# A change to a kernel

A Trainium2 kernel in raw Bass. Each change is traced through the code before it is run; then its result is given, and at the end why.

## The inputs

From the reference program:

~~~python
D_MODEL = 2048
BATCH = 1
SEQ = 2048
DEPTH = 1
CHUNK = 64
MEM_TOKENS = 256
MIX_WIDTH = D_MODEL
A_HEAD_DIM = 64
A_WIDTH = MIX_WIDTH // 2
A_HEADS = A_WIDTH // A_HEAD_DIM
A_KV_HEADS = max(1, A_HEADS // 8)
A_GROUP = A_HEADS // A_KV_HEADS
A_KV_WIDTH = A_KV_HEADS * A_HEAD_DIM
WINDOW = 128
WINDOW_CHUNKS = WINDOW // CHUNK
A_KEYS = WINDOW_CHUNKS * CHUNK
CONV_WIDTH = MIX_WIDTH // 4
CONV_TAPS = 3
MEM_HEADS = 4
MEM_WIDTH = MIX_WIDTH - A_WIDTH - CONV_WIDTH
MEM_HEAD_DIM = MEM_WIDTH // MEM_HEADS
N_BUCKETS = 32
MAX_DISTANCE = WINDOW
EPS = 1e-6
SPLIT_SIZES = (A_WIDTH, A_KV_WIDTH, A_KV_WIDTH, A_WIDTH,
               CONV_WIDTH, CONV_WIDTH, CONV_WIDTH, CONV_WIDTH,
               MEM_WIDTH, MEM_WIDTH)
IN_WIDTH = sum(SPLIT_SIZES)
kernel_name = "hymba_style_swa_sink_shortconv_memxattn_layer"
_drawn_inputs = setup_inputs
def setup_inputs(seed: int = 0) -> dict:
    key = jax.random.key(seed)
    ks = jax.random.split(key, 16)
    f32 = jnp.float32
    x = jax.random.normal(ks[0], (BATCH, SEQ, D_MODEL), f32)
    mem = jax.random.normal(ks[1], (BATCH, MEM_TOKENS, D_MODEL), f32)
    ln_gain = 1.0 + 0.02 * jax.random.normal(ks[2], (DEPTH, D_MODEL), f32)
    w_in = jax.random.normal(ks[3], (DEPTH, D_MODEL, IN_WIDTH), f32) * D_MODEL ** -0.5
    q_norm_a = 1.0 + 0.02 * jax.random.normal(ks[4], (DEPTH, A_HEAD_DIM), f32)
    k_norm_a = 1.0 + 0.02 * jax.random.normal(ks[5], (DEPTH, A_HEAD_DIM), f32)
    sinks = 0.5 * jax.random.normal(ks[6], (DEPTH, A_HEADS), f32)
    conv_w = jax.random.normal(ks[7], (DEPTH, CONV_TAPS, CONV_WIDTH), f32) * CONV_TAPS ** -0.5
    mem_ln_gain = 1.0 + 0.02 * jax.random.normal(ks[8], (DEPTH, D_MODEL), f32)
    w_mem_kv = jax.random.normal(ks[9], (DEPTH, D_MODEL, 2 * MEM_WIDTH), f32) * D_MODEL ** -0.5
    q_norm_m = 1.0 + 0.02 * jax.random.normal(ks[10], (DEPTH, MEM_HEAD_DIM), f32)
    k_norm_m = 1.0 + 0.02 * jax.random.normal(ks[11], (DEPTH, MEM_HEAD_DIM), f32)
    w_out = jax.random.normal(ks[12], (DEPTH, MIX_WIDTH, D_MODEL), f32) * MIX_WIDTH ** -0.5
    rel_bias = 0.5 * jax.random.normal(ks[13], (N_BUCKETS, A_HEADS), f32)
    return {"x": x, "mem": mem, "ln_gain": ln_gain, "w_in": w_in,
            "q_norm_a": q_norm_a, "k_norm_a": k_norm_a, "sinks": sinks, "conv_w": conv_w,
            "mem_ln_gain": mem_ln_gain, "w_mem_kv": w_mem_kv, "q_norm_m": q_norm_m,
            "k_norm_m": k_norm_m, "w_out": w_out, "rel_bias": rel_bias}
def setup_inputs(seed=0):
    import zlib
    import numpy as np
    out = dict(_drawn_inputs(seed))
    spreads = {}
    factors = {'ln_gain': 4.698,
     'q_norm_a': 57.51,
     'k_norm_a': 49.679,
     'sinks': 8.0,
     'mem_ln_gain': 41.3,
     'q_norm_m': 40.006,
     'k_norm_m': 40.375,
     'rel_bias': 8.0}
    for name, (base, spread) in spreads.items():
        noise = np.random.default_rng([zlib.crc32(name.encode()), seed]).standard_normal(out[name].shape)
        drawn = base * np.exp(spread * noise) if base else spread * noise
        out[name] = __import__('jax').numpy.asarray(drawn.astype(out[name].dtype))
    for name, factor in factors.items():
        out[name] = (out[name] * factor).astype(out[name].dtype)
    return out
~~~

## The kernel

This version passes the check below. Parts that the changes do not touch are left out, as marked.

~~~python
import itertools
import math
from contextlib import ExitStack
import numpy as np
import concourse.bass as bass
from concourse import mybir
F32 = mybir.dt.float32
F32R = mybir.dt.float32r
ALU = mybir.AluOpType
ACT = mybir.ActivationFunctionType
AX = mybir.AxisListType
P = 128
# ... lines 13 to 15 left out
A_HEAD, A_KV = 64, 2
# ... lines 17 to 22 left out
TOK = 512
GROUPS = SEQ // TOK
KT = D // P
TT = TOK // P
CHUNKS = TOK // CHUNK
SLOT = 1024
HALF = SLOT // 2
KV_SLOTS, SB_SLOTS = 4, 8
Q_A, KV_A, G_A, B_C, C_C, X_C, G_C, Q_M, G_M = 0, 1024, 1280, 2304, 2816, 3328, 3840, 4352, 4864
TOKEN_BLOCKS = ("KV", "QA0", "QA1", "QM")
BLOCKS = ["KV", "QA0", "QA1", "QM", "C", "X", "B"]
COLUMN = {"KV": KV_A, "QM": Q_M, "QA0": Q_A, "QA1": Q_A + 512, "C": C_C, "X": X_C, "B": B_C}
GROUP_SLOTS = KV_SLOTS + SB_SLOTS * (len(BLOCKS) - 1)
MEM_SLOTS = 2 * SB_SLOTS
OUT_BASE = MEM_SLOTS + GROUPS * GROUP_SLOTS
USES = len(BLOCKS)
MEM_USES = 2
MEM_DONE = 2
DONE = 3 * USES
# ... lines 42 to 72 left out
for _j, _b in enumerate(BLOCKS):
    _s += KV_SLOTS if _b == "KV" else SB_SLOTS
# ... lines 75 to 100 left out
PAIRS = 8
# ... lines 102 to 148 left out
def program(nc, x, mem, ln_gain, w_in, q_norm_a, k_norm_a, sinks, conv_w, mem_ln_gain, w_mem_kv,
# ... lines 150 to 154 left out
    with ctx:
        def sb(name, shape, dt=F32):
            return ctx.enter_context(nc.sbuf_tensor(name, shape, dt))
        def bank(name, shape):
            return ctx.enter_context(nc.psum_tensor(name, shape, F32))
        def sem(name):
            return ctx.enter_context(nc.semaphore(name))
        mix_at = -(-nc.sbuf_base // 32) * 32
        mix_hi = sb("mix_hi", [P, KT, TOK], F32R)
        mix_lo = sb("mix_lo", [P, KT, TOK], F32R)
        ungated = nc.alloc_sbuf_tensor_at("ungated", [P, KT, TOK], F32, offset=mix_at)
        early = nc.alloc_sbuf_tensor_at("early", [P, KT, TOK], F32, offset=mix_at + KT * TOK * 4)
        xt_at = -(-nc.sbuf_base // 32) * 32
        xt = sb("xt", [P, D])
        vals_at = -(-nc.sbuf_base // 32) * 32
        vals = sb("vals", [P, CHUNKS, A_KV, 2, A_HEAD], F32R)
        h_at = -(-nc.sbuf_base // 32) * 32
        h_hi = sb("h_hi", [P, KT, TOK], F32R)
        h_lo = sb("h_lo", [P, KT, TOK], F32R)
        x_low = nc.alloc_sbuf_tensor_at("x_low", [P, KT, TOK], F32, offset=h_at)
        half_top = nc.alloc_sbuf_tensor_at("half_top", [P, KT, TOK], F32,
# ... lines 176 to 183 stand in the diff
        keys = sb("keys", [P, A_KV, CHUNK + TOK])
        s_sum = nc.alloc_sbuf_tensor_at("s_sum", [P, 2, 512], F32, offset=keys_at)
        bias = sb("bias", [P, 8, KEYS])
        v_carry = sb("v_carry", [P, 2 * P])
        u3_at = -(-nc.sbuf_base // 32) * 32
        mem_k = sb("mem_k", [P, M_HEADS, MEM])
        mem_v_at = -(-nc.sbuf_base // 32) * 32
        mem_v = sb("mem_v", [P, 2, 512])
        p1 = xt[:, :].rearrange("p (t c) -> p t c", t=TT)
        u2 = nc.alloc_sbuf_tensor_at("u2", [P, TT, 512], F32, offset=vals_at)
        u3 = nc.alloc_sbuf_tensor_at("u3", [P, TT, 512], F32, offset=u3_at)
        ring_at = -(-nc.sbuf_base // 32) * 32
        probs = sb("probs", [P, 2, 512])
        squares = nc.alloc_sbuf_tensor_at("squares", [P, D], F32, offset=ring_at)
# ... lines 198 to 201 left out
        a_hi = nc.alloc_sbuf_tensor_at("a_hi", [P, 4, 512], F32R, offset=ring_at)
        a_lo = nc.alloc_sbuf_tensor_at("a_lo", [P, 4, 512], F32R, offset=ring_at + 4 * 512 * 4)
        a_hi_0 = nc.alloc_sbuf_tensor_at("a_hi_0", [P, 4, 512], F32R, offset=stage_at)
        a_lo_0 = nc.alloc_sbuf_tensor_at("a_lo_0", [P, 4, 512], F32R, offset=xt_at)
        ident = sb("ident", [P, P])
        minus_half = sb("minus_half", [P, 16])
        vec_rows = nc.alloc_sbuf_tensor_at("vec_rows", [VECS, P], F32, offset=mem_v_at)
# ... lines 209 to 235 left out
        acc = [bank(f"acc{b}", [P, 512]) for b in range(4)]
# ... lines 237 to 256 left out
        half_used = sem("half_used")
        dense_done = sem("dense_done")
        bank_free = [sem(f"bank_free{b}") for b in range(4)]
# ... lines 260 to 262 left out
        dve_low = sem("dve_low")
        first_in = [sem(f"first_in{i}") for i in range(TT)]
        x_squares = sem("x_squares")
        x_meaned = sem("x_meaned")
        x_scaled = sem("x_scaled")
        x_rstd = sem("x_rstd")
        x_turned = sem("x_turned")
        x_flipped = sem("x_flipped")
        x_hi = sem("x_hi")
        x_free = sem("x_free")
# ... lines 273 to 278 stand in the diff
        q_turned = sem("q_turned")
        q_out = [sem(f"q_out{kind}") for kind in range(3)]
        q_in = [sem(f"q_in{kind}") for kind in range(3)]
        k_squared = sem("k_squared")
        k_summed = sem("k_summed")
        k_meaned = sem("k_meaned")
        k_rstd = sem("k_rstd")
        k_normed = sem("k_normed")
        k_turned = sem("k_turned")
        k_ready = sem("k_ready")
# ... lines 289 to 334 left out
        OUT_DONE = GROUPS * 3 * USES + MEM_DONE
        def lows_of(count):
            return 2 * count - sum(1 for n in DVE_LOWS if n < count)
        def first_low_stands(eng, count):
            eng.wait_ge(lo_ready, lows_of(count) + 1)
        def second_low_stands(eng, count):
            if count in DVE_LOWS:
                eng.wait_ge(dve_low, DVE_LOWS.index(count) + 1)
            else:
                eng.wait_ge(lo_ready, lows_of(count) + 2)
        def product_stands(eng, r, i, t):
            n = r * len(PRODUCTS) + i
            if t < 3:
                eng.wait_ge(dense_done, OUT_DONE + 3 * n + t + 1)
            else:
                eng.wait_ge(half_used, 2 * (OUT_BASE + PRODUCT_SLOTS * (n + 1)))
        def product_banks(r, i):
            one, other = (ps_s, ps_t, ps_z, ps_o), acc
# ... lines 353 to 404 left out
        def out_block(r, token_half, column_half):
            row, col = (r // 4) * 1024 + 512 * token_half, (r % 2) * 1024 + 512 * column_half
            return slice(row, row + 512), slice(col, col + 512)
        def sums_stand(eng, done, b, slots):
            if b < 3:
                eng.wait_ge(dense_done, done + b + 1)
            else:
                eng.wait_ge(half_used, 2 * slots)
# ... lines 413 to 416 left out
        def q_blocks(kind):
            return slice(12, 16) if kind == 2 else slice(4 * kind, 4 * kind + 4)
# ... lines 419 to 422 left out
        def a_query(a, c, p):
            rows = slice(64 * (p // 2), 64 * (p // 2) + 64)
# ... lines 425 to 428 left out
        def h_fetch(eng, group, kq, to, landed):
            eng.dma_start(to.rearrange("p (x y) -> p x y", y=4 * 32),
# ... lines 431 to 452 left out
        def low_load(eng, kq):
            eng.wait_ge(half_used, 2 * OUT_BASE - 16 + 4 * kq + 4)
# ... lines 455 to 471 left out
        def _(sp):
# ... lines 473 to 505 left out
            for i, src in enumerate((q_norm_a, k_norm_a)):
                sp.dma_start(vec_rows[NORMS + i:NORMS + i + 1, :].rearrange("o (h d) -> o h d", h=2),
                             src.unsqueeze(1).broadcast_to([1, 2, A_HEAD])).then_inc(vecs_in, 16)
# ... lines 509 to 537 left out
            for g in range(GROUPS):
                base = g * GROUP_SLOTS + MEM_SLOTS
# ... lines 540 to 583 left out
        def _(pool):
# ... lines 585 to 591 left out
            def low(slot_mod, count):
                for half in range(1 if count in DVE_LOWS else 2):
                    at = 2 * (slot_mod % 2) + half
                    pool.wait_ge(hi_ready, 2 * count + half + 1)
                    nc.gpsimd.tensor_tensor(w_lo[:, at, :],
                                            raw[:, slot_mod, HALF * half:HALF * half + HALF],
                                            w_hi[:, at, :].bitcast(F32),
                                            ALU.subtract).then_inc(lo_ready, 1)
# ... lines 600 to 602 left out
            def query_root(g, kind, part):
                cols = slice(16 * part, 16 * part + 16)
                rsqrt(q_scale[:, cols], q_mean[:, cols], 16, q_meaned, g * 3 + kind + 1, q_rstd)
            def h_low(g, k):
                pool.wait_ge(x_hi, HIGH_QUADS + KT + g * KT + k + 1)
                nc.gpsimd.tensor_tensor(in_32s(h_lo[:, k, :]), x_row(h_buffer(k // 4), k),
                                        in_32s(h_hi[:, k, :].bitcast(F32)),
                                        ALU.subtract).then_inc(x_free, 1)
            def t_sum(g, n, first):
                done = 4 * (SB_SLOTS * g + n)
                b11, b12, b21, b22 = (stage[:, c, :] for c in range(4))
                if first == 0:
                    pool.wait_ge(t_in, 32 * (SB_SLOTS * g + n + 1))
                    nc.gpsimd.tensor_tensor(b11, b12, b11, ALU.subtract).then_inc(t_step, 1)
                    nc.gpsimd.tensor_tensor(b12, b22, b12, ALU.subtract).then_inc(t_step, 1)
                else:
                    pool.wait_ge(t_step, done + 2)
                    nc.gpsimd.tensor_tensor(b22, b22, b11, ALU.subtract).then_inc(t_step, 1)
                    pool.wait_ge(t_step, done + 3)
                    nc.gpsimd.tensor_tensor(b21, b21, b22, ALU.subtract).then_inc(t_step, 1)
# ... lines 623 to 635 left out
            for g in range(GROUPS):
                base = g * GROUP_SLOTS + MEM_SLOTS
# ... lines 638 to 655 left out
            def add_resid(r, to, t, made, loaded):
                pool.wait_ge(sums_read, reads_of(r) + made)
                pool.wait_ge(stage_in, 64 * nth_pair(r) + loaded)
                nc.gpsimd.tensor_tensor(to[:, t, :], to[:, t, :], stage[:, t, :],
                                        ALU.add).then_inc(resid_added, 1)
            def mix(r, block, first, end):
                quarter, rows = gated_rows(r, block)
                gates = {"c11": stage, "c22": u3, "c21": p1, "c12": u2}[block]
                if first == 0:
                    pool.wait_ge(half_in[quarter + 4 * (block[1] == "2")], 16 * (r // 4) + 16)
                for t in range(first, end):
                    pool.wait_ge(silu_ready, 16 * nth_pair(r) + MIXED_COUNT[block] + t + 1)
                    to = rows[:, 4 * quarter + t, :]
                    nc.gpsimd.tensor_tensor(to, gates[:, t, :], to, ALU.mult).then_inc(mixed, 1)
# ... lines 670 to 687 left out
        def _(act):
# ... lines 689 to 694 left out
            for b in (2, 3):
                act.sem_inc(bank_free[b], MEM_USES)
            def high(slot_mod, count, early_slot=False):
                act.wait_ge(raw_in[slot_mod], (count - slot_mod) * 4 + 16)
                for half in range(2):
                    if not early_slot:
                        act.wait_ge(half_used, 2 * (count - 2) + half + 1)
                    nc.scalar.activation(w_hi[:, 2 * (slot_mod % 2) + half, :],
                                         raw[:, slot_mod, HALF * half:HALF * half + HALF],
                                         ACT.Copy).then_inc(hi_ready, 1)
# ... lines 705 to 731 left out
            def x_scale_of(g, n):
                act.wait_ge(x_rstd, 2 + TT + g * TT + n + 1)
                act.wait_ge(x_squares, 2 + TT + g * TT + n + 1)
                nc.scalar.activation(x_bufs[n % 2], x_bufs[n % 2], ACT.Copy,
# ... lines 736 to 747 left out
            def half_load(r, n):
                if r < 2:
                    act.wait_ge(half_used, 2 * OUT_BASE)
# ... lines 751 to 757 left out
            def first_high(k):
                act.wait_ge(x_turned, 8 + k + 1)
                nc.scalar.activation(h_hi[:, k, :], turn_banks[k % 2][:, :], ACT.Copy,
                                     scale=gain[:, k:k + 1]).then_inc(x_hi, 1)
            def mem_high(quad):
                tile, q = quad % 2, quad // 2
                act.wait_ge(x_turned, quad + 1)
                for j in range(4):
                    k = 4 * q + j
                    hi = nc.scalar.activation(mix_hi[:, k, P * tile:P * tile + P],
                                              mem_banks[quad % 4][:, j * P:j * P + P],
                                              ACT.Copy, scale=mem_gain[:, k:k + 1])
                hi.then_inc(x_hi, 1)
            def h_high(g, k):
                act.wait_ge(h_in[k // 4], 16 * g + 16)
                act.wait_ge(half_used, 2 * (MEM_SLOTS + (g + 1) * GROUP_SLOTS - SB_SLOTS) + k + 1)
                nc.scalar.activation(in_32s(h_hi[:, k, :]), x_row(h_buffer(k // 4), k),
                                     ACT.Copy).then_inc(x_hi, 1)
            def rows_store(g, quarter):
                if quarter == 2:
                    for b in range(4):
                        act.wait_ge(bank_free[b], (g + 1) * USES + MEM_USES)
# ... lines 780 to 784 left out
            def t_load(g, n):
                act.wait_ge(k_turned, g + 3)
                act.wait_ge(t_stored, 16 * (SB_SLOTS * g + n))
                for half in range(2):
# ... lines 789 to 792 left out
                    act.dma_start(stage[:, :, :].rearrange("p (h n) c -> p h n c", h=2)[:, :, half, :],
                                  src[:, col:col + 512].rearrange(
                                      "(h k p) c -> k p h c", h=2, p=P)[n]).then_inc(t_in, 16)
            def t_store(g, n):
                act.wait_ge(t_step, 4 * (SB_SLOTS * g + n + 1))
                act.dma_start(w_sums[g, :, P * n:P * n + P, :].rearrange("s p c -> p s c"),
                              stage[:, :, :]).then_inc(t_stored, 16)
            def values_kv(g, slots):
                act.wait_ge(valued, g * UNITS + 1)
                act.wait_ge(t_stored, 16 * SB_SLOTS * g)
                act.wait_ge(k_turned, g + 2)
                nc.scalar.activation(vals[0:64, 0].rearrange("p a b c -> p (a b c)"),
# ... lines 805 to 815 stand in the diff
                    values_kv(g, slots)
                elif name in TOKEN_BLOCKS:
                    rows = early[:, q_blocks(j - 1), :]
                    if name == "QM":
                        act.wait_ge(h_stored, 16 * TT * (g + 1))
                    for t in range(4):
                        sums_stand(act, done, t, slots)
                        nc.scalar.activation(rows[:, t, :], acc[t][:, :],
                                             ACT.Copy).then_inc(bank_free[t], 1)
                elif name == "C":
                    act.wait_ge(x_flipped, (g + 1) * TT + 1)
                    for b in range(4):
                        sums_stand(act, done, b, slots)
                        nc.scalar.activation(ungated[:, 8 + b, :], acc[b][:, :],
                                             ACT.Copy).then_inc(bank_free[b], 1)
            def query_squares(j, name, g):
                if name in TOKEN_BLOCKS and name != "KV":
                    for t in range(4):
                        act.wait_ge(bank_free[t], g * USES + MEM_USES + j + 1)
# ... lines 835 to 837 left out
            def conv_latest_tap(g):
                for b in range(4):
                    act.wait_ge(bank_free[b], g * USES + MEM_USES + 6)
                    nc.scalar.activation(ungated[:, 8 + b, :], early[:, 8 + b, :], ACT.Copy,
# ... lines 842 to 860 left out
            def probs_high(g, u):
# ... lines 862 to 867 left out
                nc.scalar.activation(pt_hi[:, :], probs_t[:, u % 2, :, :].rearrange("p a q -> p (a q)"),
                                     ACT.Copy).then_inc(pt_high, 1)
            def attention_out(g, u):
# ... lines 871 to 873 left out
                if kind == "M":
                    to = ungated[:, 12 + 2 * c:14 + 2 * c, :].rearrange(
                        "p b (t i q) -> p b t i q", t=TT, i=4)[:, :, :, a, :]
                    nc.scalar.activation(to, ps_o[:, 0:256].rearrange("p (h t q) -> p h t q", h=2, t=TT),
                                         ACT.Copy).then_inc(o_ready, 1)
                else:
                    o = ps_o[:, :].rearrange("p (b h e q) -> p h b e q", b=4, h=2, e=2)
                    for h in range(2):
                        cp = nc.scalar.activation(
                            ungated[64 * h:64 * h + 64, 4 * a:4 * a + 4, CHUNK * c:CHUNK * c + CHUNK
                                    ].rearrange("p b (e q) -> p b e q", e=2),
                            o[64:128, h], ACT.Copy)
                    cp.then_inc(o_low, 1)
            act.wait_ge(vecs_turned, 1)
            nc.scalar.activation(vecs[:, 0:KT], ps_o[:, 0:KT], ACT.Copy).then_inc(vecs_ready, 1)
# ... lines 889 to 894 left out
            for s in range(MEM_SLOTS):
                if s == SB_SLOTS - 1:
                    act.wait_ge(x_rstd, 2)
                    for m in range(2):
                        act.wait_ge(half_used, 2 * SB_SLOTS) if m else act.wait_ge(dense_done, 1)
                        nc.scalar.activation(stage[:, 2 + m, :], acc[m][:, :], ACT.Copy,
                                             scale=mem_scale[:, m:m + 1]).then_inc(bank_free[m], 1)
                if s == MEM_SLOTS - 1:
                    for m in range(2):
                        act.wait_ge(half_used, 2 * MEM_SLOTS) if m else act.wait_ge(dense_done, 2)
                        nc.scalar.activation(mem_v[:, m, :], acc[m][:, :], ACT.Copy,
                                             scale=mem_scale[:, m:m + 1]).then_inc(bank_free[m], 1)
                high((s + 2) % 4, s + 2)
                if s == VECS_AT:
                    act.wait_ge(vecs_turned, 2)
                    nc.scalar.activation(vecs[:, KT:VECS], ps_z[:, KT:VECS],
                                         ACT.Copy).then_inc(vecs_ready, 1)
                if s in FIRST_SQUARE_AT:
                    first_square(FIRST_SQUARE_AT[s])
                if s == BIAS_AT:
                    act.wait_ge(bias_mm, 1)
                    nc.scalar.activation(bias_out_rows, ps_o[0:16, 0:REL],
                                         ACT.Copy).then_inc(bias_sb, 1)
# ... lines 918 to 921 left out
            def a_high(j, h):
# ... lines 923 to 940 left out
                if j >= 2:
                    act.wait_ge(half_used, 2 * (OUT_BASE + j - 2) + h + 1)
# ... lines 943 to 946 left out
                nc.scalar.activation(in_32s(a_parts(j, h)[0]), a_source(j, h),
                                     ACT.Copy).then_inc(a_hi_ready, 1)
            for g in range(GROUPS):
                base = g * GROUP_SLOTS + MEM_SLOTS
                last = g == GROUPS - 1
                for s in range(GROUP_SLOTS):
# ... lines 953 to 961 left out
                    if s in LAST_SLOT:
                        evacuate(*LAST_SLOT[s], g, base + s + 1)
                    if s == CONV_FIRST_AT:
                        conv_latest_tap(g)
                    high((s + 2) % 4, base + s + 2)
# ... lines 967 to 995 left out
            def gate_silu(r, block):
                gp = nth_pair(r)
                if block == "c11":
                    if r == 0:
                        act.wait_ge(half_used, 2 * (OUT_BASE + 2))
# ... lines 1001 to 1003 left out
                for t in range(TT):
# ... lines 1005 to 1008 left out
                    else:
                        i = {"c22": 4, "c21": 5, "c12": 6}[block]
                        act.wait_ge(sums_read, reads_of(r) + reads_in(r, i) - 4 + t + 1)
                        to = {"c22": u3, "c21": p1, "c12": u2}[block][:, t, :]
                        nc.scalar.activation(to, to, ACT.Silu).then_inc(silu_ready, 1)
            def rows_of(dram, r, token_half, column_half):
                rows, cols = out_block(r, token_half, column_half)
                return dram[rows, cols].rearrange("(t p) c -> p t c", p=P)
            for j in range(OUT_SLOTS):
# ... lines 1018 to 1024 left out
                if at == PRODUCT_SLOTS:
                    buffer_free(act, r, "c21")
                    for t in range(TT):
                        product_stands(act, r, 0, t)
                        nc.scalar.activation(p1[:, t, :], product_banks(r, 0)[t][:, :],
                                             ACT.Copy).then_inc(p1_kept, 1)
# ... lines 1031 to 1047 left out
                if at == 2:
                    act.wait_ge(mixed, 32 * (r // 4) + 20)
                    act.wait_ge(resid_added, 12 * n)
                    act.dma_start(stage[:, :, :], rows_of(x, r, 0, 1)).then_inc(stage_in, 16)
                if at == 11:
                    act.wait_ge(resid_added, 12 * n + 4)
                    act.dma_start(stage[:, :, :], rows_of(x, r, 0, 0)).then_inc(stage_in, 16)
                if at == 14:
                    act.wait_ge(sums_read, reads_of(r) + 8)
                    act.dma_start(rows_of(out, r, 0, 0), stage[:, :, :]).then_inc(stored["c11"], 16)
                if at == 16:
                    act.wait_ge(stored["c11"], 16 * n + 16)
                    act.dma_start(stage[:, :, :], rows_of(x, r, 1, 1)).then_inc(stage_in, 16)
                if at == 20:
                    act.wait_ge(resid_added, 12 * n + 8)
                    act.dma_start(stage[:, :, :], rows_of(x, r, 1, 0)).then_inc(stage_in, 16)
# ... lines 1064 to 1069 left out
            for t in range(TT):
                act.wait_ge(sums_read, reads_of(PAIRS) - TT + t + 1)
                rows, cols = out_block(PAIRS - 1, 0, 1)
                act.dma_start(out[rows, cols].rearrange("(t p) c -> t p c", p=P)[t], u2[:, t, :]
# ... lines 1074 to 1078 left out
        def _(dve):
# ... lines 1080 to 1085 left out
            def first_mean(tile):
# ... lines 1087 to 1089 left out
                nc.vector.tensor_scalar(x_mean[:, 1:2], x_sq[:, 0:1], 1.0 / D, EPS,
                                        ALU.mult, ALU.add).then_inc(x_meaned, 1)
# ... lines 1092 to 1096 left out
            def first_low(k):
                dve.wait_ge(x_hi, HIGH_QUADS + k + 1)
                nc.vector.scalar_tensor_tensor(
                    out=h_lo[:, k, :], in0=turn_banks[k % 2][:, :], scalar=gain[:, k:k + 1],
                    in1=h_hi[:, k, :].bitcast(F32), op0=ALU.mult,
                    op1=ALU.subtract).then_inc(x_free, 1)
            def mem_low(quad):
# ... lines 1104 to 1108 left out
                for j in range(4):
                    k = 4 * q + j
                    last = nc.vector.scalar_tensor_tensor(
# ... lines 1112 to 1114 left out
                        op0=ALU.mult, op1=ALU.subtract)
# ... lines 1116 to 1125 left out
            def weight_low(count):
                at = 2 * (count % 2) + 1
                dve.wait_ge(hi_ready, 2 * count + 2)
                nc.vector.tensor_tensor(w_lo[:, at, :], raw[:, count % 4, HALF:],
                                        w_hi[:, at, :].bitcast(F32), ALU.subtract).then_inc(dve_low, 1)
            def x_mean_of(g, n):
                dve.wait_ge(x_squares, 2 + TT + g * TT + n + 1)
                nc.vector.tensor_scalar(x_mean[:, 1:2], x_sq[:, 0:1], 1.0 / D, EPS,
                                        ALU.mult, ALU.add).then_inc(x_meaned, 1)
# ... lines 1135 to 1152 left out
            def key_means(rows, sq, width, count, raw_wait):
                raw_wait()
                nc.vector.tensor_tensor(sq, rows, rows, ALU.mult).then_inc(k_squared, 1)
                dve.wait_ge(k_squared, count)
                nc.vector.tensor_reduce(k_sq[:, :], sq.rearrange("p (h d) -> p h d", d=width), AX.X,
                                        ALU.add).then_inc(k_summed, 1)
                dve.wait_ge(k_summed, count)
                nc.vector.tensor_scalar(k_mean[:, :], k_sq[:, :], 1.0 / width, EPS,
                                        ALU.mult, ALU.add).then_inc(k_meaned, 1)
            def key_scale(rows, heads, width, count):
                dve.wait_ge(k_rstd, count)
                r = rows.rearrange("p (h d) -> p h d", d=width)
                nc.vector.tensor_tensor(r, r, k_scale[:, :].unsqueeze(2).broadcast_to([P, heads, width]),
                                        ALU.mult).then_inc(k_normed, 1)
            def keys_in(g):
# ... lines 1168 to 1170 left out
                dve.wait_ge(k_ready, g * 2 + 1)
                for a in range(A_KV):
                    for half in range(2):
                        last = nc.vector.tensor_scalar(
                            keys[64 * half:64 * half + 64, a, CHUNK:],
                            ps_t[64 * a:64 * a + 64, :], key_gain[64 * a:64 * a + 64, 0:1], None,
                            ALU.mult)
                last.then_inc(k_ready, 1)
            def values_low(g, slots):
# ... lines 1180 to 1192 stand in the diff
                dve.wait_ge(carried, g + 1)
                nc.vector.tensor_copy(v_carry[64:128, :], v[64:128, CHUNKS - 1, :]
                                      ).then_inc(v_ready, 1)
            def query_means(g, kind):
                n = QCOLS[kind]
                dve.wait_ge(q_squared, g * 3 + kind + 1)
                nc.vector.tensor_reduce(
                    q_sq[:, 0:n], ungated[:, q_blocks(kind), :].rearrange(
                        "p t (h d) -> p (t h) d", h=n // 4), AX.X, ALU.add).then_inc(q_summed, 1)
                dve.wait_ge(q_summed, g * 3 + kind + 1)
                nc.vector.tensor_scalar(q_mean[:, 0:n], q_sq[:, 0:n], n / 4 / 512, EPS,
                                        ALU.mult, ALU.add).then_inc(q_meaned, 1)
            def scale_queries(g, kind, part):
                n = QCOLS[kind]
                dve.wait_ge(q_rstd, g * 5 + Q_PARTS_DONE[kind] - Q_PARTS[kind] + part + 1)
                t = slice(TT // Q_PARTS[kind] * part, TT // Q_PARTS[kind] * (part + 1))
# ... lines 1209 to 1212 left out
            def turn_queries(g, kind, first, end):
                parts = Q_PARTS_DONE[kind] - Q_PARTS[kind] + (end - 1) // (TT // Q_PARTS[kind]) + 1
                dve.wait_ge(q_normed, g * 5 + parts)
                for t in range(first, end):
                    rows = early[:, q_blocks(kind), :][:, t, :].rearrange("p (h c j) -> p j h c", h=4, j=4)
                    if kind == 2:
                        to = flat(ungated, kind).rearrange("p (j h t a) -> p j h t a", j=4, h=4, t=TT)[
                            :, :, :, t, :]
                    else:
                        to = flat(ungated, kind).rearrange("p (j t h a) -> p j t h a", j=4, h=4, t=TT)[
                            :, :, t, :, :]
                    last = nc.vector.transpose(to, rows)
                if end == 4:
                    last.then_inc(q_turned, 1)
            def probs_low(g, u):
                dve.wait_ge(pt_high, g * LOCAL_UNITS + LOCAL[u] + 1)
                nc.vector.tensor_tensor(pt_lo[:, :],
                                        probs_t[:, u % 2, :, :].rearrange("p a q -> p (a q)"),
                                        pt_hi[:, :].bitcast(F32), ALU.subtract).then_inc(probs_t_ready, 1)
            def attention_sum(g, u):
# ... lines 1233 to 1235 left out
                for h in range(2):
                    o = ungated[64 * h:64 * h + 64, 4 * a:4 * a + 4, CHUNK * c:CHUNK * c + CHUNK
                                ].rearrange("p b (e q) -> p b e q", e=2)
                    last = nc.vector.tensor_tensor(o, hi[:, h], o, ALU.add)
# ... lines 1240 to 1247 left out
            def softmax(g, u):
# ... lines 1249 to 1260 left out
                else:
# ... lines 1262 to 1264 left out
                    for half in range(2):
                        last = nc.vector.tensor_tensor(
                            pb[:, 256 * half:256 * half + 256], pair_bank(2 * half)[:, 0:256],
                            bias[:, 4 * a + 2 * half:4 * a + 2 * half + 2, :].rearrange(
                                "p b k -> p (b k)"), ALU.add)
                    last.then_inc(biased, 1)
                    dve.wait_ge(biased, A + 1)
                    if c == 0:
                        dve.wait_ge(unmasked, min(g, 1) + 1)
                        prev = pb.rearrange("p (b k) -> p b k", b=4)[:, :, 0:CHUNK]
                        nc.vector.tensor_scalar(prev, prev, prev_mask[:, 0:1], None,
                                                ALU.add).then_inc(masked, 1)
# ... lines 1277 to 1283 left out
                    nc.vector.tensor_tensor(sink_in[:, :], sink_p[:, 4 * a:4 * a + 4], shift[:, :],
                                            ALU.add).then_inc(sink_ready, 1)
                    beside_exp(g, UNIT_SLOTS[u])
                    dve.wait_ge(exped, U + 2)
                    nc.vector.tensor_tensor(denom[:, :], total[:, :], sink_exp,
                                            ALU.add).then_inc(denom_ready, 1)
# ... lines 1290 to 1303 left out
            def conv_block(g, b):
# ... lines 1305 to 1310 left out
                link(nc.vector.scalar_tensor_tensor(
                    out=y[:, 1:], in0=u[:, 0:TOK - 1], scalar=taps[:, 1, b:b + 1], in1=y[:, 1:],
                    op0=ALU.mult, op1=ALU.add), 1)
                link(nc.vector.scalar_tensor_tensor(
                    out=y[:, 2:], in0=u[:, 0:TOK - 2], scalar=taps[:, 0, b:b + 1], in1=y[:, 2:],
                    op0=ALU.mult, op1=ALU.add), 2)
            def edge_products(g):
# ... lines 1318 to 1325 left out
                nc.vector.tensor_tensor(edge[:, :, 0], edge[:, :, 0], edge_of[:, :],
                                        ALU.add).then_inc(edge_step, 1)
            def conv_edges(g):
# ... lines 1329 to 1331 left out
                nc.vector.tensor_tensor(y, y, edge[:, :, :], ALU.add).then_inc(conv_step, 1)
                nc.vector.tensor_copy(carry[:, :, :], early[:, 8:12, TOK - 2:TOK]).then_inc(conv_step, 1)
                dve.wait_ge(conv_step, g * CONV_STEPS + 2)
            def evacuate(j, name, g, slots):
# ... lines 1336 to 1338 left out
                elif name == "X":
                    dve.wait_ge(h_stored, 16 * TT * (g + 1))
                    for b in range(4):
                        dve.wait_ge(bank_free[b], g * USES + MEM_USES + j)
                        sums_stand(dve, done, b, slots)
                        nc.vector.tensor_tensor(early[:, 8 + b, :], acc[b][:, :],
                                                ungated[:, 8 + b, :], ALU.mult
                                                ).then_inc(bank_free[b], 1)
                elif name == "B":
                    for b in range(4):
                        sums_stand(dve, done, b, slots)
                        y = ungated[:, 8 + b, :]
                        nc.vector.tensor_tensor(y, acc[b][:, :], y, ALU.mult).then_inc(bank_free[b], 1)
# ... lines 1352 to 1369 left out
            for i, width in enumerate((A_HEAD, M_HEAD)):
                nc.vector.scalar_tensor_tensor(
                    out=key_gain[:, i:i + 1], in0=norm_in[:, 2 * i:2 * i + 1],
                    scalar=width ** -0.5, in1=norm_in[:, 2 * i + 1:2 * i + 2],
                    op0=ALU.mult, op1=ALU.mult).then_inc(c_dve, 1)
            dve.wait_ge(c_dve, 5)
            def mem_raw():
                for m in range(2):
                    dve.wait_ge(bank_free[m], 1)
# ... lines 1379 to 1381 left out
            mem_keys = stage[:, 2:4, :].rearrange("p m c -> p (m c)")
            key_means(mem_keys, xt[:, 0:1024], M_HEAD, 1, mem_raw)
# ... lines 1384 to 1403 left out
            def a_sum(j, h):
# ... lines 1405 to 1407 left out
                if name == "S3":
                    ins = (a_tile(r, "low", HALF_K + k), s2, ALU.subtract)
                elif name == "S1":
                    ins = (a_tile(r, "top", k), s2, ALU.add)
                elif name == "S4":
# ... lines 1413 to 1416 left out
                    ins = (a_tile(r, "top", HALF_K + k), s2, ALU.subtract)
# ... lines 1418 to 1422 left out
            def a_low(j, h):
                dve.wait_ge(a_hi_ready, 2 * j + h + 1)
                hi, lo = a_parts(j, h)
                nc.vector.tensor_tensor(in_32s(lo), a_source(j, h), in_32s(hi.bitcast(F32)),
                                        ALU.subtract).then_inc(a_lo_ready, 1)
            def s2_tiles(r, n):
# ... lines 1429 to 1435 left out
                for k in (k0, k0 + 1):
                    low = a_tile(r, "low", k)
                    nc.vector.tensor_tensor(low, low, a_tile(r, "top", k),
                                            ALU.subtract).then_inc(s2_step, 1)
                for k in (k0, k0 + 1):
                    low = a_tile(r, "low", k)
                    dve.wait_ge(s2_step, 16 * (r // 2) + 4 * n + (k - k0) + 1)
                    nc.vector.tensor_tensor(low, low, a_tile(r, "low", HALF_K + k),
                                            ALU.add).then_inc(s2_step, 1)
            def last_mix(r, block, first, end):
# ... lines 1446 to 1450 left out
                for t in range(first, end):
                    dve.wait_ge(silu_ready, 16 * nth_pair(r) + MIXED_COUNT[block] + t + 1)
                    to = rows[:, 4 * quarter + t, :]
                    nc.vector.tensor_tensor(to, gates[:, t, :], to, ALU.mult).then_inc(mixed, 1)
            def combine(r, i):
                out_to, addend = {1: (u2, p1), 2: (stage, stage), 3: (u3, p1), 4: (u3, u3), 5: (p1, p1),
# ... lines 1457 to 1471 left out
                for t in range(TT):
                    product_stands(dve, r, i, t)
                    nc.vector.tensor_tensor(out_to[:, t, :], product_banks(r, i)[t][:, :],
                                            addend[:, t, :], ALU.add).then_inc(sums_read, 1)
            for g in range(GROUPS):
                base = g * GROUP_SLOTS + MEM_SLOTS
                last = g == GROUPS - 1
                for s in range(GROUP_SLOTS):
                    if last and s >= GROUP_SLOTS - 2:
                        for h in range(2):
                            a_low(s - GROUP_SLOTS + 2, h)
                    if s in LAST_SLOT:
# ... lines 1484 to 1491 stand in the diff
                    if s == EDGES_AT:
                        edge_products(g)
                    if s in VALUES_AT and UNIT[VALUES_AT[s]][0] == "A":
                        attention_sum(g, VALUES_AT[s])
                    if s in SPLIT_AT and s not in SCORES_AT:
                        probs_low(g, SPLIT_AT[s])
                    if s in SCORES_AT:
                        softmax(g, SCORES_AT[s])
                        turn_probs(g, SCORES_AT[s])
# ... lines 1501 to 1537 left out
        def _(pe):
# ... lines 1539 to 1548 left out
            def in_order(inner, banks, bank_major):
                if bank_major:
                    return [(h, kk, b) for b in range(banks) for h in range(2) for kk in range(inner)]
                return [(h, kk, b) for h in range(2) for b in range(banks) for kk in range(inner)]
            def feature_slot(s, par, count, uses):
                edge_slot = s == 0 or s == SB_SLOTS - 1
                first_low_stands(pe, count)
                if edge_slot:
                    second_low_stands(pe, count)
                for h, kk, b in in_order(1, 4, edge_slot):
                    if s == 0 and h == 0:
                        pe.wait_ge(bank_free[b], uses)
                    if not edge_slot and h == 1 and b == 0:
                        second_low_stands(pe, count)
                    k, c = 2 * s + h, P * b
                    last = split_product(
                        acc[b][:, :], (w_hi[:, 2 * par + h, c:c + P], w_lo[:, 2 * par + h, c:c + P]),
                        (h_hi[:, k, :], h_lo[:, k, :]), k == 0, k == KT - 1)
                    if s == SB_SLOTS - 1 and h == 1 and b < 3:
                        last.then_inc(dense_done, 1)
                    if b == 3:
                        last.then_inc(half_used, 1)
            def token_slot(s, slots, par, count, uses, hi, lo, tiles):
                per = KT // slots
                inner = per // 2
                width = SLOT // per
                edge_slot = s == 0 or s == slots - 1
                first_low_stands(pe, count)
                if edge_slot:
                    second_low_stands(pe, count)
                for h, kk, t in in_order(inner, tiles, edge_slot):
                    if s == 0 and uses is not None and h == kk == 0:
                        pe.wait_ge(bank_free[t], uses)
                    if not edge_slot and h == 1 and t == kk == 0:
                        second_low_stands(pe, count)
                    k, c = per * s + inner * h + kk, width * kk
                    last = split_product(
                        acc[t][:, 0:width], (hi[:, k, P * t:P * t + P], lo[:, k, P * t:P * t + P]),
                        (w_hi[:, 2 * par + h, c:c + width], w_lo[:, 2 * par + h, c:c + width]),
                        s == h == kk == 0, s == slots - 1 and h == 1 and kk == inner - 1)
# ... lines 1589 to 1594 stand in the diff
                banks, par = product_banks(r, i), j % 2
                first_low_stands(pe, OUT_BASE + j)
                pe.wait_ge(a_lo_ready, 2 * j + 1)
                for h in range(2):
                    if h == 1:
                        second_low_stands(pe, OUT_BASE + j)
                        pe.wait_ge(a_lo_ready, 2 * j + 2)
                    for t in range(TT):
                        if s == h == 0:
                            before_product(r, i, t)
                        cols = slice(P * t, P * t + P)
                        at = 2 * par + h
                        first = s == h == 0 and i in OPENS
                        hi, lo = a_parts(j, h)
                        if gating(r):
                            st, mv = (w_hi[:, at, cols], w_lo[:, at, cols]), (hi, lo)
                        else:
                            st, mv = (hi[:, cols], lo[:, cols]), (w_hi[:, at, :], w_lo[:, at, :])
                        nc.tensor.matmul(banks[t][:, :], st[0], mv[0],
                                         start=first, stop=False, skip_group_check=True)
                        nc.tensor.matmul(banks[t][:, :], st[0], mv[1],
                                         start=False, stop=False, skip_group_check=True)
                        last = nc.tensor.matmul(banks[t][:, :], st[1], mv[0],
                                                start=False, stop=s == 3 and h == 1,
                                                skip_group_check=True)
                        if s == 3 and h == 1 and t < 3:
                            last.then_inc(dense_done, 1)
                        if t == 3:
                            last.then_inc(half_used, 1)
            def before_product(r, i, t):
# ... lines 1625 to 1638 left out
                else:
                    pe.wait_ge(bank_free[t], GROUPS * USES + MEM_USES)
# ... lines 1641 to 1656 left out
            def scores(g, u):
# ... lines 1658 to 1676 left out
                else:
# ... lines 1678 to 1681 left out
                    for p in PAIR_ORDER:
                        rows = slice(64 * (p // 2), 64 * (p // 2) + 64)
# ... lines 1684 to 1688 left out
            def values(g, u):
# ... lines 1690 to 1705 left out
                else:
                    if LOCAL[u] == 0:
                        pe.wait_ge(v_ready, g + 1)
                    v = vals[:, c, a].rearrange("p b c -> p (b c)")
# ... lines 1710 to 1712 left out
            def turn_keys(g):
# ... lines 1714 to 1717 left out
                for t in range(TT):
                    last = nc.tensor.transpose(ps_t[:, P * t:P * t + P],
                                               stage[:, 2, P * t:P * t + P], ident[:, :])
# ... lines 1721 to 1723 left out
            for s in range(MEM_SLOTS):
                if s < SB_SLOTS and s % 2 == 0:
                    pe.wait_ge(x_free, s + 2)
                token_slot(s % 8, SB_SLOTS, s % 2, s, 1 if s == 8 else None, mix_hi, mix_lo, 2)
# ... lines 1728 to 1741 left out
                if s == K_TURN_MEM:
                    pe.wait_ge(k_normed, 1)
                    pe.wait_ge(bias_sb, 1)
                    for half in range(2):
                        for h in range(M_HEADS):
                            last = nc.tensor.transpose(
                                (ps_o if half == 0 else ps_z)[:, P * h:P * h + P],
                                stage[:, 2 + half, P * h:P * h + P], ident[:, :])
                        last.then_inc(k_turned, 1)
            for g in range(GROUPS):
                base = g * GROUP_SLOTS + MEM_SLOTS
                at = 0
                for j, name in enumerate(BLOCKS):
                    uses = g * USES + MEM_USES + j
                    for s in range(KV_SLOTS if name == "KV" else SB_SLOTS):
# ... lines 1757 to 1763 stand in the diff
                            feature_slot(s, at % 2, base + at, uses)
                        if at in VALUES_AT:
                            values(g, VALUES_AT[at])
                        if at in SCORES_AT:
                            scores(g, SCORES_AT[at])
                        if at == K_TURN_SLOT:
                            turn_keys(g)
                        at += 1
            for j in range(OUT_SLOTS):
# ... lines 1773 to 1775 left out
def kernel(**inputs):
# ... lines 1777 to 1780 left out
    for name in _INS:
        a = np.ascontiguousarray(inputs[name])
        if name == "sinks":
            a = a[0].reshape(A_KV, 4, 2).transpose(1, 0, 2)
            a = np.ascontiguousarray(np.repeat(np.repeat(a.reshape(4, 4), 2, axis=1), 32, axis=0))
        if name == "rel_bias":
            a = np.ascontiguousarray(a.reshape(BUCKETS, A_KV, 4, 2).transpose(0, 2, 1, 3).reshape(
# ... lines 1788 to 1805 left out
~~~

## The check

Each version is built for the chip and then run in the instruction-level simulator with its race detector on. The run must end, and the outputs must be finite and agree with the reference within bounds. A version can fail by a data race, a semaphore race, a deadlock, NaN or inf, wrong values, a read of memory that it has not written, or a refusal by the build. The simulator fills memory that was never written with NaN and refuses most reads of bytes that still belong to an earlier tile.

## Change 1, to the kernel above

~~~diff
--- before.py
+++ after.py
@@ -176,8 +176,8 @@
                                            offset=h_at + KT * TOK * 4)
         x_top, half_low = early, ungated
         raw = sb("raw", [P, 4, SLOT])
-        w_hi = sb("w_hi", [P, 4, HALF], F32R)
-        w_lo = sb("w_lo", [P, 4, HALF], F32R)
+        w_both = sb("w_both", [P, 2, 4, HALF], F32R)
+        w_hi, w_lo = w_both[:, 0], w_both[:, 1]
         stage_at = -(-nc.sbuf_base // 32) * 32
         stage = sb("stage", [P, TT, 512])
         keys_at = -(-nc.sbuf_base // 32) * 32
@@ -273,6 +273,8 @@
         carried = sem("carried")
         v_hi = sem("v_hi")
         v_ready = sem("v_ready")
+        v_low = sem("v_low")
+        kv_copied = sem("kv_copied")
         pt_high = sem("pt_high")
         o_low = sem("o_low")
         q_normed = sem("q_normed")
@@ -805,11 +807,15 @@
                                      v_carry[64:128, :], ACT.Copy).then_inc(carried, 1)
                 for t in range(TT):
                     sums_stand(act, g * DONE + MEM_DONE, t, slots)
-                    nc.scalar.activation(vals[:, 2 * t + 1, :, 0, :],
-                                         acc[t][:, 128:256].rearrange("p (a c) -> p a c", a=A_KV),
-                                         ACT.Copy)
-                    nc.scalar.activation(stage[:, 2, t * P:t * P + P], acc[t][:, 0:128],
-                                         ACT.Copy).then_inc(v_hi, 1)
+                    nc.scalar.activation(stage[:, 2:4, t * P:t * P + P],
+                                         acc[t][:, 256:512].rearrange("p (a c) -> p a c", a=2),
+                                         ACT.Copy).then_inc(kv_copied, 1)
+                for t in range(TT):
+                    act.wait_ge(bank_free[t], g * USES + MEM_USES + 1)
+                nc.scalar.activation(
+                    vals[:, :, :, :, :].rearrange("p (t w) a b c -> p w t a b c", w=2)[:, 1, :, :, 0, :],
+                    stage[:, 3, :].rearrange("p (t a c) -> p t a c", t=TT, a=A_KV),
+                    ACT.Copy).then_inc(v_hi, 1)
             def evacuate(j, name, g, slots):
                 done = g * DONE + MEM_DONE + 3 * j
                 if name == "KV":
@@ -1180,13 +1186,17 @@
                 v = vals[:, :, :, :, :].rearrange("p w a b c -> p w (a b c)").bitcast(F32)
                 w = vals[:, :, :, :, :].rearrange("p w a b c -> p w (a b c)")
                 for t in range(TT):
-                    dve.wait_ge(v_hi, g * 4 + t + 1)
-                    nc.vector.tensor_tensor(vals[:, 2 * t + 1, :, 1, :],
-                                            acc[t][:, 128:256].rearrange("p (a c) -> p a c", a=A_KV),
-                                            vals[:, 2 * t + 1, :, 0, :].bitcast(F32),
-                                            ALU.subtract).then_inc(bank_free[t], 1)
+                    dve.wait_ge(kv_copied, TT * g + t + 1)
+                    to = stage[:, 2:4, t * P:t * P + P]
+                    nc.vector.tensor_tensor(to, acc[t][:, 0:256].rearrange("p (a c) -> p a c", a=2), to,
+                                            ALU.add).then_inc(bank_free[t], 1)
+                dve.wait_ge(v_hi, g + 1)
+                odd = vals[:, :, :, :, :].rearrange("p (t w) a b c -> p w t a b c", w=2)[:, 1]
+                nc.vector.tensor_tensor(odd[:, :, :, 1, :],
+                                        stage[:, 3, :].rearrange("p (t a c) -> p t a c", t=TT, a=A_KV),
+                                        odd[:, :, :, 0, :].bitcast(F32), ALU.subtract).then_inc(v_low, 1)
+                dve.wait_ge(v_low, g + 1)
                 for t in range(TT):
-                    dve.wait_ge(bank_free[t], g * USES + MEM_USES + 1)
                     last = nc.vector.tensor_copy(w[64:128, 2 * t, :], v[0:64, 2 * t + 1, :])
                     if t < TT - 1:
                         nc.vector.tensor_copy(w[0:64, 2 * t + 2, :], v[64:128, 2 * t + 1, :])
@@ -1484,8 +1494,9 @@
                         evacuate(*LAST_SLOT[s], g, base + s + 1)
                     if s == KV_SLOTS:
                         def kv_raw():
-                            dve.wait_ge(v_hi, g * 4 + 4)
-                        key_means(stage[:, 2, :], stage[:, 3, :], A_HEAD, g + 2, kv_raw)
+                            for t in range(TT):
+                                dve.wait_ge(bank_free[t], g * USES + MEM_USES + 1)
+                        key_means(stage[:, 2, :], stage[:, 1, :], A_HEAD, g + 2, kv_raw)
                         key_scale(stage[:, 2, :], 8, A_HEAD, g + 2)
                     if s == K_TURN_SLOT:
                         keys_in(g)
@@ -1589,6 +1600,29 @@
                     if s == slots - 1 and h == 1 and kk == inner - 1 and t < tiles - 1:
                         last.then_inc(dense_done, 1)
                     if t == tiles - 1 and kk == inner - 1:
+                        last.then_inc(half_used, 1)
+            def key_value_slot(s, par, count, uses):
+                width = SLOT // 4
+                edge_slot = s == 0 or s == KV_SLOTS - 1
+                first_low_stands(pe, count)
+                if edge_slot:
+                    second_low_stands(pe, count)
+                for h, kk, t in in_order(2, TT, edge_slot):
+                    if s == 0 and h == kk == 0:
+                        pe.wait_ge(bank_free[t], uses)
+                    if not edge_slot and h == 1 and t == kk == 0:
+                        second_low_stands(pe, count)
+                    k, cols = 4 * s + 2 * h + kk, slice(width * kk, width * kk + width)
+                    tokens = slice(P * t, P * t + P)
+                    final = s == KV_SLOTS - 1 and h == kk == 1
+                    nc.tensor.matmul(acc[t][:, :], h_hi[:, k, tokens], w_both[:, :, 2 * par + h, cols],
+                                     start=k == 0, stop=final, skip_group_check=True)
+                    last = nc.tensor.matmul(acc[t][:, 0:width], h_lo[:, k, tokens],
+                                            w_hi[:, 2 * par + h, cols], start=False, stop=final,
+                                            skip_group_check=True)
+                    if final and t < TT - 1:
+                        last.then_inc(dense_done, 1)
+                    if t == TT - 1 and kk == 1:
                         last.then_inc(half_used, 1)
             def product_slot(j):
                 r, i, s = j // PAIR_SLOTS, j % PAIR_SLOTS // PRODUCT_SLOTS, j % PRODUCT_SLOTS
@@ -1757,7 +1791,7 @@
                         if at < KV_SLOTS:
                             pe.wait_ge(x_free, 8 + g * KT + 4 * at + 4)
                         if name == "KV":
-                            token_slot(s, KV_SLOTS, at % 2, base + at, uses, h_hi, h_lo, TT)
+                            key_value_slot(s, at % 2, base + at, uses)
                         elif name in TOKEN_BLOCKS:
                             token_slot(s, SB_SLOTS, at % 2, base + at, uses, h_hi, h_lo, TT)
                         else:
~~~

### Trace

1. Hunks in order.
 - Allocation: `w_hi` and `w_lo` become views of one `w_both [P, 2, 4, HALF]` F32R.
 - Semaphores: `v_low` and `kv_copied` are added.
 - `values_kv` (ACT): copies `acc[t][:, 256:512]` into `stage[:, 2:4]`, waits for `bank_free`, then makes the high parts of the odd windows of `vals` in one activation with one `v_hi`.
 - `values_low` (DVE): adds `acc[t][:, 0:256]` into `stage`, frees the bank, makes the low parts, increments `v_low`.
 - `kv_raw`/`key_means`: waits on `bank_free`; the squares move from `stage[:, 3]` to `stage[:, 1]`.
 - PE: new `key_value_slot`, 512 columns wide over `acc[0..3]`, called for KV.

2. Space and views. The old pair was 2 × 4 × 512 × 4 = 16384 bytes per partition; `w_both` is 2 × 4 × 512 × 4 = 16384. Later offsets do not move. `w_both[:, 0]` has shape [P, 4, 512], so `w_hi[:, 2 * (slot_mod % 2) + half, :]` names the same kind of row as before. Writers are `high`, `low` and `weight_low`, through the new views. Closed.

3. PE indices. For KV, SLOT / 4 = 256 = `width`. s=0: h=0, kk=0 gives k=0, columns 0:256; kk=1 gives k=1, columns 256:512; h=1 gives k=2, 3. s=2, h=1, kk=0 gives k=10. s=3, h=kk=1 gives k=15. This is the old `per * s + inner * h + kk` with per=4, inner=2. All 16 k are covered once.

4. Does the arithmetic keep all three products? The first matmul has stationary `h_hi` and moving `[P, 2, 256]`: columns 0:256 receive h_hi·w_hi, columns 256:512 receive h_hi·w_lo. The second adds h_lo·w_hi to 0:256. The two halves sum to the old three terms. The moving operand has 512 elements and the output is 512 fp32, exactly one 2 KiB bank. The output is written `[P, 512]` against a moving `[P, 2, 256]`; the element counts agree, and the Trainium skill does not say that the two must have like dimensions. Residual doubt for the build only.

5. Accumulation bits. `start=k == 0` falls once per bank, on the full-width matmul. The PSUM page says that this clears the bits over the bank and sets those of the columns written, all 512 here. The following `start=False` at 0:256 accumulates. In bank-major order bank 0 completes k=0..3 before bank 1 opens, and separate banks do not clear one another. Closed.

6. PE counts. `dense_done`: s=3, h=kk=1, t=0,1,2 gives three, matching DONE = 3 * USES. `half_used`: t=3, kk=1, for h=0 and h=1, gives two per slot. In slot 0 the h=0 increment comes in t=3's pass, after every bank's h=0 matmuls; PE matmuls complete in order, so ACT's refill of that half is safe. In slot 1 the loops run h, t, kk, with `second_low_stands` met at h=1, t=kk=0. Every read of a half follows its low wait, and the low follows the high. Closed.

7. ACT copies. For t=0, g=0, `sums_stand` waits for `dense_done` 2+0+1 = 3; for t=3 it waits for `half_used`, 2 × slots. Source [P, 2, 128] and destination `stage[:, 2:4, 128t:128t+128]` agree: key residue to plane 2, value residue to plane 3. The guards above are `t_stored` 128·g and `k_turned` g+2. The memory phase gives 2 and each `turn_keys` one more, so group g-1's transposes have read plane 2. Planes 2 and 3 are free.

8. DVE adds, and bank conflicts. DVE waits for `kv_copied` 4g+t+1: 1..4 at g=0, 13..16 at g=3. ACT's increment is attached to the read of `acc[t]`, so ACT has finished with that bank when DVE starts. Only one input is in PSUM. The output coincides exactly with `to`. `bank_free[t]` follows both readers, so PE's QA0 wait at g·7+2+1 is sound. The dropped per-bank `v_hi` order is replaced by this chain.

9. Can ACT and DVE wait on each other? ACT emits four `kv_copied`, then waits for `bank_free[t]` ≥ 7g+3. DVE emits the four increments needing only `kv_copied`, then waits for `v_hi` g+1, which ACT then gives. Before that point at slot 3, does DVE need something that ACT issues after `values_kv`, such as `high(base+5)`? The printed DVE loop places `evacuate` ahead of the rest of the slot. The `weight_low` calls stand in omitted lines; the printed lines show no such earlier need. PE finishes slot 3 with highs issued at slot 1. No cycle appears.

10. High values. The output view is p t a c with steps 512, 128, 1 and window 2t+1, b=0. The input is `stage[:, 3]` at 128t+64a+c, which is the old `acc[t][:, 128:256]` order. All four DVE adds are waited for. Three free dimensions fit a 4-D pattern. Overwriting `vals` is still behind `valued`.

11. Low values. `odd[:, :, :, 1, :]` has shape [P, 4, 2, 64], like both inputs. For `tensor_tensor` the skill names three 3-D patterns; with the partition carried separately, t, a, c are three pairs. All operands start at partition 0, so no quadrant difference arises. The read of plane 3 after DVE's own adds is ordered through `bank_free` → ACT → `v_hi`. The window copies read both parts: high by `v_hi`, low by `dve.wait_ge(v_low, g + 1)`. The skill's same-engine stale-read warning is met by that wait.

12. Is plane 3 still needed when overwritten? The old squares would have landed there; the new ones go to plane 1. The next writer of plane 3 is `t_load`, behind `k_turned` g+3. That follows `k_normed`, issued after DVE passed `v_low` g+1 and `v_hi` g+1: the slots argument base+s+1 for a four-slot block puts the KV evacuation at s=3, ahead of `key_means` at s=4. Both readers are done.

13. Is plane 1 idle at slot 4? Group g-1's `t_store` is finished through ACT's `t_stored` wait, carried to DVE by `kv_copied`. The current `t_load` waits for `k_turned` g+3, which follows the squares' reduction via `k_summed`, `k_meaned`, `k_rstd`, `k_normed`. Some stage aliases in setup are left out and cannot be checked; the printed ones, `a_hi_0` and memory planes 2 and 3, do not overlap in time.

14. `key_means` reads plane 2, written by DVE's adds. `kv_raw` waits for all four `bank_free` at 7g+3, so the read after write is ordered. A later QA0 increment only raises the count. Any other wait on `v_hi`, whose count fell from 4 to 1 per group, would be in unseen lines; both printed waits are converted.

15. Weighing: no fault follows from the printed lines. The riskiest new access is ACT's read of `stage[:, 3, :]` after DVE's adds, closed by `act.wait_ge(bank_free[t], g * USES + MEM_USES + 1)`. Remaining doubts are the builder's view of the matmul shapes and hidden users of `stage[:, 1]`. The forecast is that the version should pass.

Verdict before the run: it passes the check (chance of passing: 84 in 100).

### Result

The version passed the check. It also gave the right result on a Trainium2 chip.

## Why change 1 passed

A near version read memory that it had not written, or went out of bounds:

~~~text
RuntimeError: Attempt to read data for sbuf tensor w_both (id: 17) accessed memory that's potentially conflicting with
  - w_hi_53 (line 181, 
~~~

From that version to this one:

~~~diff
--- before.py
+++ after.py
@@ -177,8 +177,6 @@
         x_top, half_low = early, ungated
         raw = sb("raw", [P, 4, SLOT])
-        w_at = -(-nc.sbuf_base // 32) * 32
         w_both = sb("w_both", [P, 2, 4, HALF], F32R)
-        w_hi = nc.alloc_sbuf_tensor_at("w_hi", [P, 4, HALF], F32R, offset=w_at)
-        w_lo = nc.alloc_sbuf_tensor_at("w_lo", [P, 4, HALF], F32R, offset=w_at + 4 * HALF * 4)
+        w_hi, w_lo = w_both[:, 0], w_both[:, 1]
         stage_at = -(-nc.sbuf_base // 32) * 32
         stage = sb("stage", [P, TT, 512])
~~~

The new matmul reads high and low weights at once: `w_both[:, :, 2 * par + h, cols]`. Those bytes are written under other names: `high` writes `w_hi`, while the Pool `low` and the DVE `weight_low` write `w_lo`. What keeps this right is `w_hi, w_lo = w_both[:, 0], w_both[:, 1]`: both names are slices of the one tensor that PE reads.

The near version placed separate tensors `w_hi` and `w_lo` at `w_at` and `w_at + 4 * HALF * 4` over `w_both`. The addresses were the same, 8192 bytes for each half, but nothing wrote through `w_both`. Its message refuses a read of `w_both` as potentially conflicting with `w_hi_53`. The rule comes from that message and the stated check: the simulator refuses most reads that touch bytes that belong to another, overlapping tensor. It is an ownership rule of the simulator; the near version's behaviour on a chip is not run.

The other risks also close. The first matmul opens all 512 columns of its bank with `start=k == 0`, and the 256-column one adds with `start=False`. Each bank is freed only by the DVE add, which waits for `kv_copied` after ACT's read. ACT reads the summed values only after `act.wait_ge(bank_free[t], g * USES + MEM_USES + 1)`, and the window copies wait for `v_low`.

The trace in hindsight. The forecast was right. Step 2 settled the place that broke in the near version: it named the writers `high`, `low` and `weight_low` as going through the new views. It treated this mainly as a check of names and size, and step 15 ranked the `stage[:, 3, :]` read as riskier. Steps 5, 8, 10 and 11 closed the accumulation and the ordering. The pass settles step 4's doubt about a `[P, 2, 256]` moving operand against a `[P, 512]` output. It also shows no fault from the unseen users of `stage[:, 1]` or `v_hi` left open in steps 13 and 14. Steps 9, 13 and 14 rested partly on left-out lines.

To carry over. When a change lets one instruction read two buffers as a single wider tensor, check that every writer reaches those bytes through slices of that same tensor, not through separate tensors allocated at equal offsets.
